# A change to a kernel

A Trainium2 kernel in raw Bass. Each change is traced through the code before it is run; then its result is given, and at the end why.

## The inputs

From the reference program:

~~~python
D_MODEL = 1024
BATCH = 1
SEQ = 512
DEPTH = 1
DEC_BATCH = 8
DEC_SEQ = 4
PAST_LEN = 2048
PAGE_SIZE = 128
HEAD_DIM = 64
N_Q_HEADS = 16
N_KV_HEADS = 2
GQA_GROUP = N_Q_HEADS // N_KV_HEADS
WINDOW = 128
ROPE_THETA = 10000.0
POOL_WIDTH = D_MODEL
POOL_WINDOWS = (2, 4, 8, 16)
N_POOL_GROUPS = len(POOL_WINDOWS)
POOL_GROUP_WIDTH = POOL_WIDTH // N_POOL_GROUPS
POOL_STATE_LEN = max(POOL_WINDOWS) - 1
N_EXPERT_GROUPS = 4
EXPERTS_PER_GROUP = 8
N_EXPERTS = N_EXPERT_GROUPS * EXPERTS_PER_GROUP
TOP_K_INNER = 2
D_EXPERT = 512
MOE_BLOCK = 128
RMS_EPS = 1e-6
Q_W = N_Q_HEADS * HEAD_DIM
KV_W = N_KV_HEADS * HEAD_DIM
OFF_K = Q_W
OFF_V = OFF_K + KV_W
OFF_U = OFF_V + KV_W
OFF_GA = OFF_U + POOL_WIDTH
OFF_GP = OFF_GA + D_MODEL
IN_W = OFF_GP + D_MODEL
kernel_name = 'hybrid_swa_sink_pool_hmoe_step'
_drawn_inputs = setup_inputs
def setup_inputs(seed: int = 0) -> dict:
    key = jax.random.key(seed)
    ks = jax.random.split(key, 24)
    L = DEPTH
    C = POOL_GROUP_WIDTH
    nrm = lambda k, shape, scale: jax.random.normal(k, shape, jnp.float32) * scale
    return {
        'x_prompt': nrm(ks[0], (BATCH, SEQ, D_MODEL), 1.0),
        'x_sample': nrm(ks[1], (DEC_BATCH, DEC_SEQ, D_MODEL), 1.0),
        'cache_k': nrm(ks[2], (L, DEC_BATCH, WINDOW, N_KV_HEADS, HEAD_DIM), 1.0),
        'cache_v': nrm(ks[3], (L, DEC_BATCH, WINDOW, N_KV_HEADS, HEAD_DIM), 1.0),
        'state_pool': nrm(ks[4], (L, DEC_BATCH, POOL_STATE_LEN, POOL_WIDTH), 1.0),
        'norm_mix_g': 1.0 + nrm(ks[5], (L, D_MODEL), 0.05),
        'w_in': nrm(ks[6], (L, D_MODEL, IN_W), D_MODEL ** -0.5),
        'q_norm_g': 1.0 + nrm(ks[7], (L, HEAD_DIM), 0.05),
        'k_norm_g': 1.0 + nrm(ks[8], (L, HEAD_DIM), 0.05),
        'attn_sinks': nrm(ks[9], (L, N_Q_HEADS), 1.0),
        'w_attn_branch': nrm(ks[10], (L, Q_W, D_MODEL), Q_W ** -0.5),
        'pool_mix_w': nrm(ks[11], (L, N_POOL_GROUPS, C, C), C ** -0.5),
        'pool_scale': 1.0 + nrm(ks[12], (L, POOL_WIDTH), 0.1),
        'w_pool_branch': nrm(ks[13], (L, POOL_WIDTH, D_MODEL), POOL_WIDTH ** -0.5),
        'w_out': nrm(ks[14], (L, D_MODEL, D_MODEL), D_MODEL ** -0.5),
        'norm_ffn_g': 1.0 + nrm(ks[15], (L, D_MODEL), 0.05),
        'w_route_group': nrm(ks[16], (L, D_MODEL, N_EXPERT_GROUPS), D_MODEL ** -0.5),
        'b_route_group': nrm(ks[17], (L, N_EXPERT_GROUPS), 0.01),
        'w_route_expert': nrm(ks[18], (L, D_MODEL, N_EXPERTS), D_MODEL ** -0.5),
        'b_route_expert': nrm(ks[19], (L, N_EXPERTS), 0.01),
        'w_expert_gate': nrm(ks[20], (L, N_EXPERTS, D_MODEL, D_EXPERT), D_MODEL ** -0.5),
        'w_expert_up': nrm(ks[21], (L, N_EXPERTS, D_MODEL, D_EXPERT), D_MODEL ** -0.5),
        'w_expert_down': nrm(ks[22], (L, N_EXPERTS, D_EXPERT, D_MODEL), D_EXPERT ** -0.5),
    }
def setup_inputs(seed=0):
    import zlib
    import numpy as np
    out = dict(_drawn_inputs(seed))
    spreads = {}
    factors = {'q_norm_g': 3.873, 'attn_sinks': 4.606, 'b_route_group': 6.363, 'b_route_expert': 5.149}
    for name, (base, spread) in spreads.items():
        noise = np.random.default_rng([zlib.crc32(name.encode()), seed]).standard_normal(out[name].shape)
        drawn = base * np.exp(spread * noise) if base else spread * noise
        out[name] = __import__('jax').numpy.asarray(drawn.astype(out[name].dtype))
    for name, factor in factors.items():
        out[name] = (out[name] * factor).astype(out[name].dtype)
    return out
~~~

## The kernel

This version passes the check below. Parts that the changes do not touch are left out, as marked.

~~~python
from contextlib import ExitStack
import numpy as np
import concourse.bass as bass
from concourse import mybir
ALU = mybir.AluOpType
ACT = mybir.ActivationFunctionType
AX_X = mybir.AxisListType.X
F32 = mybir.dt.float32
BF16 = mybir.dt.bfloat16
U32 = mybir.dt.uint32
I32 = mybir.dt.int32
P = 128
D = 1024
KD = D // P
SEQ = 512
DEC_B, DEC_S = 8, 4
DEC = DEC_B * DEC_S
T = SEQ + DEC
NT = 5
ROWS = [P, P, P, P, DEC]
# ... lines 21 to 23 left out
NKV, NI = 2, 8
# ... lines 25 to 30 left out
NG, EG = 4, 8
NE = NG * EG
DE = 512
JX, JH = D // P, DE // P
C = 64
# ... lines 36 to 38 left out
N_CHUNK = 10
BIAS = 4096
# ... lines 41 to 43 left out
NEVER = -3.0e38
ORDER = [4, 0, 1, 2, 3]
# ... lines 46 to 48 left out
CONST = {}
# ... lines 50 to 53 left out
    CONST[_name] = (_at, _n)
    _at += _n
NCONST = _at
NFIRST = CONST["dec_mask"][0]
def constants():
# ... lines 59 to 64 left out
    for row in range(P):
        bb, s = row // 64, row % DEC_S
        for g in range(4):
            m[row, g, s + 1:128] = 0
            first = 128 + (2 * g + bb) * DEC_S
# ... lines 70 to 92 left out
def expert_at(e):
    return (e % NG) * EG + e // NG
# ... lines 95 to 98 left out
def build(nc, a, o):
    with ExitStack() as ctx:
# ... lines 101 to 104 left out
        const = sb("const", [P, NCONST])
# ... lines 106 to 122 left out
        def split(v, shape):
            if len(shape) == 1:
                return v
            names = "abcd"[:len(shape)]
            return v.rearrange(f"p ({' '.join(names)}) -> p {' '.join(names)}", **dict(zip(names, shape)))
        def area(at, *shape):
            n = int(np.prod(shape))
            assert at + n <= ARENA
            return split(arena[:, at:at + n], shape)
# ... lines 132 to 167 left out
        kcT = area(7616, DEC_B, P + DEC)
        vc_rows = area(8896, DEC_B, P)
        probs = [area(at, 2048) for at in (11968, 23936)]
# ... lines 171 to 176 stand in the diff
        split_dec = area(SPLITS + 3 * 3 * D // 2, D // 2).bitcast(BF16)
        last_rows = area(49280, D)
        x_halves = [area(at, 512) for at in (13888, 14400, 50304)]
        rest = area(50816, 512)
        pick = area(12288, 2, NT, 3, NE)
        hit = area(13248, 2, NT, C)
        w_route = area(14912, KD, NG + NE)
        x2T = [area(51328 + 512 * c, 4, P) for c in range(2)]
        dec_x2T = area(51328, KD, DEC)
        SCRATCH, SCRATCH_END = 52352, 52608
        hot = split(area(52608, 2 * (NT - 1) * C // 2).bitcast(BF16), (2, NT - 1, C))
# ... lines 188 to 195 stand in the diff
        hid = silu = area(14912, DE)[0:C, :]
        hid_words = CONST["cos"][0] + NE * 8 + NOV * NE
        hidT = [area(SCRATCH, JH, C), split(const[:, hid_words:hid_words + JH * C], (JH, C))]
        part_logits = split(const[:, CONST["before"][0]:CONST["before"][0] + (NT - 1) * (NG + NE)], (NT - 1, NG + NE))
        one_hot_bf = sb("one_hot_bf", [P, NT, NE], BF16)
        mark = sb("mark", [P, NT, NE])
# ... lines 202 to 216 left out
        ps = ctx.enter_context(nc.psum_tensor("ps", [P, 8, 512], F32))
        def cc(name, *shape):
            at, n = CONST[name]
            return split(const[:, at:at + n], shape or (n,))
        x2_rows = nc.dram_tensor("x2_rows", (T, D), F32, kind="Internal").ap()
        ident = cc("ident")
# ... lines 223 to 257 left out
        unit_merged = sem("unit_merged")
# ... lines 259 to 261 left out
        zeros_set = sem("zeros_set")
# ... lines 263 to 289 left out
        out_ready = sem("out_ready")
        x2_ready = sem("x2_ready")
        ssq2_ready = sem("ssq2_ready")
# ... lines 293 to 295 left out
        turned = sem("turned")
        x2T_taken = sem("x2T_taken")
        x2T_last = sem("x2T_last")
# ... lines 299 to 303 left out
        gexp_ready = sem("gexp_ready")
        choice_ready = sem("choice_ready")
        count_ready = sem("count_ready")
        hit_ready = sem("hit_ready")
# ... lines 308 to 311 left out
        half_moved = [sem(f"half_moved{b}") for b in range(4)]
        last_written = sem("last_written")
        item_ready = sem("item_ready")
        chunk_in = [sem(f"chunk_in{s}") for s in range(N_CHUNK)]
# ... lines 316 to 318 left out
        parts_taken = sem("parts_taken")
        lower_ready = sem("lower_ready")
        hot_ready = sem("hot_ready")
        picked = sem("picked")
# ... lines 323 to 327 left out
        ga_used = sem("ga_used")
        first_pieces = sem("first_pieces")
        gu_ready = sem("gu_ready")
# ... lines 331 to 368 left out
        def blocks(n):
            at = entry_words(entry(n))
# ... lines 371 to 391 left out
        def take_probsT(eng, copy, k):
            eng.wait_ge(pT_ready, k + 1)
            above(eng, o_ready, turns[k][0])
            copy(probsT[k % 4], ps[:, 4 - 4 * (k % 2), :]).then_inc(pT_taken[k % 2], 1)
        at = [SCRATCH]
        def take(*shape):
            n = int(np.prod(shape))
            at[0] += n
            assert at[0] <= SCRATCH_END
            return area(at[0] - n, *shape)
        logits = take(NG + NE)
# ... lines 403 to 409 stand in the diff
        def half_no(j, c):
            return 0 if j == 0 else (NT - 1) * c + j
# ... lines 412 to 415 left out
        def out_bank(h):
            return h % 4
        LAST = 2 * NT - 2
        def x_half(h):
            return last_rows[:, h // LAST * 512:(h // LAST + 1) * 512] if h % 4 == 0 else x_halves[(h - 1) % 4]
# ... lines 421 to 424 left out
        SPLIT_HALVES = [h for h in range(LAST) if h == 0 or h % 4]
# ... lines 426 to 435 left out
        SELECTED = [e for e in range(NE) if e not in GATHERED]
# ... lines 437 to 441 left out
        def up_no(e, h):
            return h if e == 0 else 3 * NE - 3 + h if e == NE - 1 else 3 * e - 1 + h
# ... lines 444 to 446 left out
        for e in range(NE):
            chunk_of[up_no(e, 0)], chunk_of[up_no(e, 1)], chunk_of[down_no(e)] = (0, e), (1, e), (2, e)
        def w_up(n):
            return area(CHUNK_AT[n % N_CHUNK], JX // 2, 2, DE)
# ... lines 451 to 466 stand in the diff
            eng.wait_ge(last_written, 32)
            eng.wait_ge(dec_written, 32)
        block = ctx.enter_context(nc.Block())
        @block.sync
        def _(sp):
# ... lines 472 to 481 left out
            sp.dma_start(const[:, 0:NFIRST], a["const"][:, 0:NFIRST]).then_inc(ident_in, 16)
# ... lines 483 to 492 left out
            sp.dma_start(const[:, NFIRST:], a["const"][:, NFIRST:]).then_inc(const_in, 16)
# ... lines 494 to 521 left out
            sp.wait_ge(unit_merged, 4)
            sp.wait_ge(kv_out, 16 * 6)
            sp.wait_ge(nu_out, 16 * 3)
            for kk in range(2):
                sp.dma_start(w_out[kk], a["w_out"][kk]).then_inc(wo_in, 16)
            sp.dma_start(w_route[:, :, 0:NG], k_major(a["w_group"])).then_inc(route_in, 16)
            sp.dma_start(w_route[:, :, NG:], k_major(a["w_expert"])).then_inc(route_in, 16)
            sp.dma_start(g_ffn[:], a["g_ffn"]).then_inc(route_in, 16)
            sp.dma_start(x_dec[0:DEC, :], a["x"][SEQ:, :]).then_inc(x_dec_in, 16)
            for h in range(1, 5):
                sp.dma_start(x_half(h), half_cols(a["x"], h)).then_inc(half_in[h - 1], 16)
            sp.dma_start(x_half(LAST), half_cols(a["x"], LAST)).then_inc(last_half_in, 16)
            def load_chunk(n):
                part, e = chunk_of[n]
                if part < 2:
# ... lines 537 to 564 stand in the diff
                    for j in range(JX // 2):
                        sp.dma_start(w_up(n)[:, j], a["w_gu"][expert_at(NE - 1), 1][:, j]).then_inc(last_up[j], 16)
                elif n == down_no(NE - 1):
                    for j in range(JH):
                        sp.dma_start(w_down(n)[:, j, :], a["w_ed"][expert_at(NE - 1)][:, j, :]).then_inc(last_down[j], 16)
# ... lines 570 to 574 left out
            with sp.If(n_item > 0):
                with sp.Fori(0, n_item) as i:
                    expert = sp.value_load(item_i[0:1, bass.ds(i, 1)], min_val=0, max_val=NE - 1)
                    for h in range(2):
                        sp.dma_start(w_up(h), a["w_gu"][bass.ds(expert, 1), h].squeeze(0)).then_inc(chunk_in[h], 16)
                    sp.dma_start(w_down(2), a["w_ed"][bass.ds(expert, 1)].squeeze(0)).then_inc(chunk_in[2], 16)
# ... lines 581 to 585 left out
        def _(pool):
            pool.memset(eps[:], EPS).then_inc(zeros_set, 1)
            pool.wait_ge(zeros_set, 1)
            pool.memset(ones_f, 1.0).then_inc(zeros_set, 1)
            for q in range(1, 4):
                pool.wait_ge(zeros_set, q + 1)
                pool.memset(v_rows[32 * q:32 * q + 32, 4, :], 0.0).then_inc(zeros_set, 1)
            pool.wait_ge(zeros_set, 5)
# ... lines 594 to 604 left out
            pool.memset(uT[:, :, 0:UP], 0.0).then_inc(zeros_set, 1)
            pool.wait_ge(c12_act, 4)
            pool.wait_ge(c21_taken, 4)
            pool.dma_start(o["up_T"], uT[:, :, UP + SEQ - UP:UP + SEQ]).then_inc(nu_out, 16)
            pool.tensor_copy(split(u_decT.rearrange("p k n -> p (k n)"), (KD, DEC_B, DEC_S)),
# ... lines 610 to 616 stand in the diff
            for h in range(1, LAST):
                pool.wait_ge(x2_ready, h + 1)
                pool.dma_start(half_cols(x2_rows, h), x_half(h)).then_inc(half_moved[(h - 1) % 4], 16)
                pool.dma_start(half_cols(o["y"], h), x_half(h)).then_inc(half_moved[(h - 1) % 4], 16)
                if 1 < h < 5:
                    pool.wait_ge(half_moved[h - 2], 32)
                    pool.wait_ge(turned, h)
                    pool.wait_ge(ssq2_ready, h)
                    pool.wait_ge(parts_taken, h)
                    pool.wait_ge(rest_ready, h)
                    pool.dma_start(x_half(h + 3), half_cols(a["x"], h + 3)).then_inc(half_moved[h - 2], 16)
# ... lines 628 to 632 left out
            def gather_x(e):
                pool.indirect_dma_start(
                    out=x_rows[e % 2][0:C, :], out_offset=None, in_=x2_rows,
                    in_offset=bass.IndirectOffsetOnAxis(ap=list_i[:, e:e + 1], axis=0),
# ... lines 637 to 643 stand in the diff
                    gather_x(e + 4)
                if e < 0:
                    continue
# ... lines 647 to 664 left out
        def _(act):
            def copy(out, in_):
                return act.activation(out, in_, ACT.Copy)
            act.wait_ge(zeros_set, 1)
# ... lines 669 to 676 left out
            for n in range(3 * NT):
                u, t = n // NT, tile_of[n]
                r, s, bank = ROWS[t], n % 2, 4 + n % 4
# ... lines 680 to 693 left out
                elif u == 0:
                    act.wait_ge(zeros_set, 5)
                    for v in range(NKV):
                        rows = slice(64 + 32 * v, 96 + 32 * v)
# ... lines 698 to 719 left out
            def take_c12(n):
                m, bank = tiles_of(n)[0], banks(n)[0]
# ... lines 722 to 836 left out
            def square(h):
# ... lines 838 to 847 left out
                ins.then_inc(ssq2_ready, 1)
            def root2(j):
                t = ORDER[j]
                r = ROWS[t]
                act.wait_ge(ssq2_ready, last_half(j) + 1)
                act.wait_ge(half_ms_ready, j + 1)
                act.activation(stat[0:r, 1, t:t + 1], ssq[0:r, 1, t:t + 1], ACT.Sqrt, bias=half_ms[0:r, t:t + 1], scale=1.0 / D)\
                   .then_inc(root2_ready, 1)
            def take_turned(h):
                act.wait_ge(turned, h + 1)
                above(act, logit_ready, h - 1)
                if h == 0:
                    copy(dec_x2T, split(ps[:, 4, 0:KD * DEC], (KD, DEC))).then_inc(x2T_taken, 1)
                    return
                copy(x2T[(h - 1) % 2], split(ps[:, 4, :], (4, P))).then_inc(x2T_taken, 1)
            def take_parts(h):
# ... lines 864 to 868 left out
                for x, left, upper, middle, lower in split_parts(h):
                    ins = copy(middle, high_words(left))
                ins.then_inc(parts_taken, 1)
            square(0)
            root2(0)
            take_turned(0)
# ... lines 875 to 889 stand in the diff
            def do_silu(e, s, scale):
                act.wait_ge(gu_ready, e + 1)
                if isinstance(e, int) and e == 0:
# ... lines 893 to 896 left out
            def take_y(e, s, turn):
# ... lines 898 to 900 left out
                copy(y_rows[s][0:C, 512:1024], ps[64:64 + C, 6 + s, :]).then_inc(y_taken[1], 1)
            def stage_x(turn, free, bank=0, s=None):
                act.wait_ge(picked, turn + 1)
                above(act, xe_ready, free)
                copy(x_picked[turn % 2 if s is None else s], ps[:, bank, :]).then_inc(x_staged, 1)
            def stage(e):
# ... lines 907 to 912 stand in the diff
            do_silu(1, 1, root_of(1))
            if 2 in SELECTED:
# ... lines 915 to 936 left out
                    take_hidT(i + NE, 0)
                    take_y(i + NE, 0, i + NE // 2)
# ... lines 939 to 948 stand in the diff
                return v.unsqueeze(1).to_broadcast((v.shape[0], n, v.shape[1]))
            tt, ts, stt = dve.tensor_tensor, dve.tensor_scalar, dve.scalar_tensor_tensor
            dve.wait_ge(g_in, 16)
            def gained(t):
                r, at = ROWS[t], t * P
                dve.wait_ge(xT_in[t], 16)
                tt(hU[:, :, at:at + r], x_cols[t], over(g_mix[:], r), ALU.mult).then_inc(hT_ready, 1)
# ... lines 956 to 959 left out
            tt(hU[:, 0:4, 0:P], x_cols[0][:, 0:4], over(g_mix[:, 0:4], P), ALU.mult).then_inc(hT_first, 1)
            dve.wait_ge(xT_rest, 16)
            tt(hU[:, 4:8, 0:P], x_cols[0][:, 4:8], over(g_mix[:, 4:8], P), ALU.mult).then_inc(hT_ready, 1)
# ... lines 963 to 985 left out
                dve.tensor_copy(before_bf, cc("before"))
# ... lines 987 to 992 left out
            def scale_hT(t):
                r, at = ROWS[t], t * P
# ... lines 995 to 1008 left out
            def take_rotT(n):
                u, t = n // NT, tile_of[n]
                r, at = ROWS[t], t * P
# ... lines 1012 to 1274 left out
            def add_out(j, c):
# ... lines 1276 to 1282 left out
                else:
# ... lines 1284 to 1287 left out
                    else:
                        dve.wait_ge(half_moved[(h - 1) % 4], 48)
                    ins = tt(x_half(h), ps[:, out_bank(h), :], x_half(h), ALU.add)
                ins.then_inc(x2_ready, 1)
            def split_half(h):
# ... lines 1293 to 1301 left out
                ins.then_inc(lower_ready, 1)
            def half_mean(j):
                t = ORDER[j]
                r = ROWS[t]
                dve.wait_ge(ssq2_ready, half_no(j, 0) + 1)
                ts(half_ms[0:r, t:t + 1], ssq[0:r, 0, t:t + 1], 1.0 / D, EPS, ALU.mult, ALU.add).then_inc(half_ms_ready, 1)
            def inverse2(j):
                t = ORDER[j]
                r = ROWS[t]
                dve.wait_ge(root2_ready, j + 1)
                dve.reciprocal(stat[0:r, 2, t:t + 1], stat[0:r, 1, t:t + 1]).then_inc(rstd2_ready, 1)
# ... lines 1313 to 1324 stand in the diff
                    base = part_logits[0:r, t, :]
                    link(stt(base, base, stat[0:r, 2, t:t + 1], r_bias[0:r, :], ALU.mult, ALU.add))
                dve.wait_ge(logit_ready, last_half(j) + 1)
                stt(lg, ps[0:r, 6, t * 36:(t + 1) * 36], stat[0:r, 2, t:t + 1], base, ALU.mult, ALU.add)\
                    .then_inc(logits_taken, 1)
                dve.wait_ge(logits_taken, j + 1)
                link(dve.tensor_reduce(gm, gl, AX_X, ALU.max))
                link(stt(g_t, gl, gm, g_rank, ALU.is_equal, ALU.mult))
# ... lines 1333 to 1359 stand in the diff
                    .then_inc(hot_ready, 1)
            def hot_places(e, turn, s):
                dve.wait_ge(picked, turn - 1)
                one_hots(s, mark[:, :, e:e + 1] if isinstance(e, int) else mark[:, :, bass.ds(e, 1)])
            def hits(j):
# ... lines 1365 to 1370 stand in the diff
                if j == 0:
# ... lines 1372 to 1378 stand in the diff
            tt(w_route, w_route, over(g_ffn[:], NG + NE), ALU.mult).then_inc(route_scaled, 1)
            dve.memset(rank[:], 0.0)
            link(dve.memset(mark[:], 0.0))
            dve.memset(pick[:, :, NT - 1], 0.0)
            dve.memset(g_diff, 0.0)
            link(dve.memset(e_diff, 0.0))
# ... lines 1385 to 1388 left out
            for j in range(1, NT):
                add_out(j, 0)
                if j < NT - 1:
                    split_half(half_no(j, 0))
# ... lines 1393 to 1398 stand in the diff
                add_out(j, 1)
                if j == 1:
                    dve.wait_ge(logit_ready, NT)
                    dve.tensor_copy(part_logits, split(ps[:, 6, 36 * NT:36 * (2 * NT - 1)], (NT - 1, NG + NE))).then_inc(first_logits, 1)
                    dve.wait_ge(first_logits, 1)
# ... lines 1404 to 1415 stand in the diff
                link(dve.memset(cum[1][:, 0:NE], 0.0))
                link(dve.tensor_copy(cum[0][:, NE:], v))
                n, s = 1, 0
# ... lines 1419 to 1421 left out
                link(tt(out, cum[s][:, NE:], v, ALU.subtract))
            def take_x(e, s):
                dve.wait_ge(xe_ready, e + 1)
                tt(xT[s], split(ps[:, x_bank(s), :], (JX, C)), over(g_ffn[:], C), ALU.mult).then_inc(xe_taken, 1)
# ... lines 1426 to 1436 left out
            def step(e, k, half, first=0, more=0, last=False):
                s = k % 2
                if not last and k + 1 + first in SELECTED:
                    turn = SELECTED.index(k + 1 + first)
# ... lines 1441 to 1448 left out
            def item_tables():
                at = [CONST["before"][0]]
                def take(*shape):
                    n = int(np.prod(shape))
                    at[0] += n
                    return split(const[:, at[0] - n:at[0]], shape)
                more, before, base = (take(NE) for _ in range(3))
# ... lines 1456 to 1459 left out
            def first_items():
                more, before, base, cums, steps, total = item_tables()
# ... lines 1462 to 1467 left out
            def last_items():
                more, before, base, cums, steps, total = item_tables()
# ... lines 1470 to 1565 left out
        def _(pe):
# ... lines 1567 to 1679 left out
            def scores(i):
# ... lines 1681 to 1696 left out
                for j in range(4):
                    for v in range(NKV):
                        rows = slice(64 * v, 64 * v + 64)
# ... lines 1700 to 1702 left out
            def probsT_turn(k):
# ... lines 1704 to 1709 left out
                for j in range(4):
                    if i == DECODE:
                        rows = d_probs[:, 2 * kb + j // 2, (j % 2) * P:(j % 2 + 1) * P]
                    else:
                        rows = split(probs[(i + 1) % 2][:, 0:8 * w], (NKV, 4, w))[:, v, j, kb * P:(kb + 1) * P]
                    ins = transpose(ps[:, 4 - 4 * (k % 2), j * P:(j + 1) * P], rows, ident)
                ins.then_inc(pT_ready, 1)
            def mixed_values(i):
                above(pe, o_taken, i)
                if i == DECODE:
                    for g in range(4):
# ... lines 1721 to 1723 left out
                        for v in range(NKV):
                            rows = slice(64 * v, 64 * v + 64)
                            mm(split(ps[rows, 5, 64 * g:64 * g + 64], (2, 32)), v_rows[:, 4, rows],
                               split(fresh, (2, 64))[:, :, 32 * v:32 * v + 32], start=True, stop=False)
                            for bb in range(2):
                                b, at = 2 * g + bb, 32 * (2 * bb + v)
# ... lines 1730 to 1734 left out
                for kb in range(len(tiles)):
                    for v in range(NKV):
                        k, rows = first_turn[i] + v * len(tiles) + kb, slice(64 * v, 64 * v + 64)
# ... lines 1738 to 1788 left out
            def dec_out():
                for k in range(KD):
                    if k == KD - 2:
                        pe.wait_ge(unit_merged, 8)
                    for q in range(4):
                        ins = mm(ps[DEC * q:DEC * (q + 1), 0, 0:D // 4], merged[:, k, SEQ:], w_out[q // 2][:, k, q % 2 * 256:(q % 2 + 1) * 256],
                                 start=k == 0, stop=k == KD - 1)
                ins.then_inc(out_ready, 1)
            def half_out(h, ks):
                j, c = half_of(h)
                t = ORDER[j]
# ... lines 1800 to 1807 stand in the diff
                pe.wait_ge(x2_ready, h + 1)
                above(pe, x2T_taken, h)
                if h == 0:
                    for k in range(KD):
# ... lines 1812 to 1825 stand in the diff
                above(pe, logits_taken, j if c == 1 else 1)
                if h >= NT:
                    pe.wait_ge(first_logits, 1)
                at = 36 * t if c == 1 else 36 * (NT + t)
                ks = range(KD) if h == 0 else range(4 * c, 4 * c + 4)
                for k in ks:
                    rows = dec_x2T[:, k, :] if h == 0 else x2T[(h - 1) % 2][:, k % 4, :]
                    ins = mm(ps[0:ROWS[t], 6, at:at + 36], rows, w_route[:, k, :], start=k == ks[0],
                             stop=k == ks[-1])
                ins.then_inc(logit_ready, 1)
            def tile_ranks(j):
                t = ORDER[j]
                above(pe, hit_ready, j)
                mm(ps[0:ROWS[t], 7, t * NE:(t + 1) * NE], ones_bf[0:1, 0:ROWS[t]], first_place[:], start=True, stop=False)
                for i in range(j):
                    mm(ps[0:ROWS[t], 7, t * NE:(t + 1) * NE], ones_bf[0:ROWS[ORDER[i]], 0:ROWS[t]],
                       one_hot_bf[0:ROWS[ORDER[i]], ORDER[i], :], start=False, stop=False)
                pe.wait_ge(choice_ready, j + 1)
                mm(ps[0:ROWS[t], 7, t * NE:(t + 1) * NE], before_bf[0:ROWS[t], 0:ROWS[t]], one_hot_bf[0:ROWS[t], t, :],
                   start=False, stop=True).then_inc(rank_ready, 1)
            def tile_list(j):
                t = ORDER[j]
                r = ROWS[t]
                pe.wait_ge(hit_ready, j + 1)
                for c in range(2):
                    ins = mm(ps[0:C, 5, 0:NE], hit[0:r, c, t, :], pick[0:r, c, t, 0, :], start=j == 0 and c == 0,
                             stop=j == NT - 1 and c == 1)
                if j == NT - 1:
                    ins.then_inc(list_ready, 1)
            pe.wait_ge(wo_in, 32)
            pe.wait_ge(unit_merged, 7)
# ... lines 1857 to 1869 left out
            def select(s, js, bank=0):
                for j in js:
                    t = ORDER[j]
                    for j, n in SELECT[j]:
                        r = 3 * DEC if j == 0 else P
                        rows = split_dec if j == 0 else split_rows[:, t, n, :] if j < NT - 1 else last_rows
                        places = hot[:, s, j, :] if j < NT - 1 else hot_last[:, s, :]
                        for c in range(2):
# ... lines 1878 to 1901 stand in the diff
                        r = ROWS[t]
                        ins = mm(out, hit[0:r, c, t, :], pick[0:r, c, t, first:first + n, :],
                                 start=c == 0 and t == 0, stop=c == 1 and t == NT - 1)
# ... lines 1905 to 1913 left out
            def turn_gathered(e, s):
                pe.wait_ge(x_full[s], 16 * len([g for g in GATHERED if g <= e and g % 2 == s]))
                rows, own = split(x_rows[s], (JX, P)), slice(64 * s, 64 * s + C)
# ... lines 1917 to 1924 left out
            def gate_up(e, s, n, more):
                pe.wait_ge(xe_taken, e + 1)
                for h, used in enumerate((ga_used, gu_ready)):
                    pieces = h == 1 and isinstance(e, int) and e == NE - 1
                    if not pieces:
                        pe.wait_ge(chunk_in[(n + h) % N_CHUNK], chunk_landed(n + h) + more[h])
                    w = w_up(n + h)
                    for jj in range(JX // 2):
# ... lines 1933 to 1941 stand in the diff
                before_transposing(hid_ready, e + 1)
                rows, own = split(hid, (JH, P)), slice(0, C)
                for j in range(JH):
                    ins = transpose(ps[:, 4, (s * JH + j) * C:(s * JH + j + 1) * C], rows[:, j, :], ident[own, own])
                ins.then_inc(hidT_ready, 1)
            def down(e, s, n, more, between=None):
                pieces = isinstance(e, int) and e == NE - 1
                pe.wait_ge(hidT_taken, e + 1)
                if not pieces:
                    pe.wait_ge(chunk_in[n % N_CHUNK], chunk_landed(n) + more)
                for q in range(2):
                    above(pe, y_taken[q], e - 1)
                for j in range(JH):
                    if between is not None and j == JH // 2:
                        turn_rows(between)
                    if pieces:
                        pe.wait_ge(last_down[j], 16)
                    for q in range(2):
                        ins = mm(ps[64 * q:64 * q + C, 6 + s, :], hidT[s][:, j, :], w_down(n)[:, j, 512 * q:512 * q + 512],
# ... lines 1961 to 1969 stand in the diff
            list_rows(ps[0:C, 4, 0:2 * NE], 1, 2)
            gate_up(1, 1, up_no(1, 0), (0, 0))
# ... lines 1972 to 1979 left out
            for e in range(2, NE):
# ... lines 1981 to 1984 left out
                gate_up(e, s, up_no(e, 0), (0, 0))
                if e < NE - 1:
                    if e + 1 in SELECTED:
                        select_rows(SELECTED.index(e + 1), SELECTED.index(e + 1) % 2)
                    down(e - 1, 1 - s, down_no(e - 1), 0, e + 1)
# ... lines 1990 to 1996 stand in the diff
                with pe.Fori(0, n_item) as i:
                    pe.wait_ge(hit_ready, i + (NT + 2))
# ... lines 1999 to 2005 stand in the diff
           w_attn_branch, pool_mix_w, pool_scale, w_pool_branch, w_out, norm_ffn_g, w_route_group,
           b_route_group, w_route_expert, b_route_expert, w_expert_gate, w_expert_up, w_expert_down):
# ... lines 2008 to 2057 left out
~~~

## The check

Each version is built for the chip and then run in the instruction-level simulator with its race detector on. The run must end, and the outputs must be finite and agree with the reference within bounds. A version can fail by a data race, a semaphore race, a deadlock, NaN or inf, wrong values, a read of memory that it has not written, or a refusal by the build. The simulator fills memory that was never written with NaN and refuses most reads of bytes that still belong to an earlier tile.

## Change 1, to the kernel above

~~~diff
--- before.py
+++ after.py
@@ -171,6 +171,7 @@
         probsT = [area(at, 512) for at in (14016, 14528, 25984, 26496)]
         d_probs = area(23936, 4, 256)
         w_out = [area(4096 * c, KD, 512) for c in range(2)]
+        last_merged = area(52992, KD, P)
         x_dec = const[:, CONST["cos"][0]:CONST["cos"][0] + D]
         SPLITS = 44160
         split_rows = split(area(SPLITS, 3 * 3 * D // 2).bitcast(BF16), (3, 3, D))
@@ -188,8 +189,9 @@
         hot_last = area(52864, 2, C)
         mark_tmp = area(52992, NT, NE)
         x_rows = [area(52992, D)[64 * s:64 * s + C, :] for s in range(2)]
-        CHUNK_AT = [8192] + [19584 + 4096 * c for c in range(6)] + [0, 4096, 15488]
+        CHUNK_AT = [8192] + [19584 + 4096 * c for c in range(6)] + [0, 15488, 4096]
         EARLY = 7
+        apart = {2: area(50304, 2, DE), 3: area(52992, 2, DE)}
         x_picked = [area(51328 + 512 * s, 512) for s in range(2)]
         y_rows = [area(50304, D)[64 * s:64 * s + C, :] for s in range(2)]
         xT = [area(13888 + s * 512, JX, C) for s in range(2)]
@@ -403,7 +405,11 @@
         g_tmp, g_pen = take(NG), take(NG)
         allowed, e_tmp = take(NG, EG), take(NG, EG)
         wide = take(2, NE)
-        g_max, g_best, e_max1, e_best1, e_max2, e_best2 = (take(1) for _ in range(6))
+        g_max, g_best, e_best1, e_best2 = (take(1) for _ in range(4))
+        spare = CONST["before"][0] + (NT - 1) * (NG + NE)
+        top = const[:, spare:spare + 8]
+        chosen = const[:, spare + 8:spare + 9]
+        e_tmp2 = split(const[:, spare + 9:spare + 9 + NE], (NG, EG))
         g_diff, g_exp = take(NT, NG), take(NT, NG)
         e_diff, e_exp = take(NT), take(NT)
         g_share, w_first, w_second = (take(NT) for _ in range(3))
@@ -451,16 +457,15 @@
         def w_down(n):
             return area(CHUNK_AT[n % N_CHUNK], JH, D)
         PIECES = 4
-        def in_pieces(n):
-            return N_CHUNK <= n < N_CHUNK + 2
         def chunk_landed(n):
-            return 16 * (n // N_CHUNK + 1) + (16 * (PIECES - 1) if n >= N_CHUNK and in_pieces(n % N_CHUNK + N_CHUNK) else 0)
-        def piece(n, q):
-            rows = area(CHUNK_AT[n % N_CHUNK], PIECES, 4096 // PIECES)[:, q]
+            extra = 3 if n % N_CHUNK == 0 else 1 if n % N_CHUNK == 1 and n > N_CHUNK else 0
+            return 16 * (n // N_CHUNK + 1 + extra)
+        def pieces(n, first, last):
+            rows = area(CHUNK_AT[n % N_CHUNK], PIECES, 4096 // PIECES)[:, first:last]
             part, e = chunk_of[n]
             if part < 2:
-                return rows, a["w_gu"][expert_at(e), part][:, q].rearrange("p u n -> p (u n)")
-            return rows, a["w_ed"][expert_at(e)][:, q]
+                return rows, a["w_gu"][expert_at(e), part][:, first:last].rearrange("p q u n -> p q (u n)")
+            return rows, a["w_ed"][expert_at(e)][:, first:last]
         def base_written(eng):
             for b in range(4):
                 eng.wait_ge(half_moved[b], 80 if b < 3 else 32)
@@ -537,28 +542,44 @@
                     sp.dma_start(w_up(n), a["w_gu"][expert_at(e), part]).then_inc(chunk_in[n % N_CHUNK], 16)
                 else:
                     sp.dma_start(w_down(n), a["w_ed"][expert_at(e)]).then_inc(chunk_in[n % N_CHUNK], 16)
-            load_chunk(0)
+            rows, source = pieces(0, 0, 2)
+            sp.dma_start(rows, source).then_inc(chunk_in[0], 16)
+            rows, source = pieces(N_CHUNK, 2, PIECES)
+            sp.dma_start(rows, source).then_inc(chunk_in[0], 16)
             sp.wait_ge(unit_merged, 8)
             for n in range(1, EARLY):
                 load_chunk(n)
             sp.wait_ge(out_ready, half_no(NT - 1, 0) + 1)
             load_chunk(EARLY)
+            sp.wait_ge(out_ready, LAST)
+            load_chunk(EARLY + 1)
+            sp.wait_ge(half_moved[2], 80)
+            sp.wait_ge(turned, LAST)
+            sp.wait_ge(ssq2_ready, LAST)
+            sp.wait_ge(parts_taken, len(SPLIT_HALVES))
+            sp.wait_ge(lower_ready, len(SPLIT_HALVES))
+            sp.dma_start(apart[2], a["w_gu"][expert_at(0), 0][:, 2]).then_inc(chunk_in[0], 16)
             sp.wait_ge(out_ready, LAST + 1)
-            load_chunk(EARLY + 1)
+            sp.dma_start(apart[3], a["w_gu"][expert_at(0), 0][:, 3]).then_inc(chunk_in[0], 16)
+            load_chunk(N_CHUNK - 1)
             sp.wait_ge(x2_ready, LAST + 1)
             sp.dma_start(half_cols(x2_rows, LAST), x_half(LAST)).then_inc(last_written, 16)
             sp.dma_start(half_cols(o["y"], LAST), x_half(LAST)).then_inc(last_written, 16)
-            load_chunk(N_CHUNK - 1)
             for n in range(N_CHUNK, 3 * NE):
                 part, e = chunk_of[n - N_CHUNK]
-                if in_pieces(n):
-                    for q in range(PIECES):
-                        if q < PIECES - 1:
-                            sp.wait_ge(first_pieces, part * (PIECES - 1) + q + 1)
+                if n == N_CHUNK:
+                    sp.wait_ge(first_pieces, 1)
+                    rows, source = pieces(n, 0, 2)
+                    sp.dma_start(rows, source).then_inc(chunk_in[0], 16)
+                    continue
+                if n == N_CHUNK + 1:
+                    for q in range(2):
+                        if q == 0:
+                            sp.wait_ge(first_pieces, 2)
                         else:
-                            sp.wait_ge((ga_used, gu_ready)[part], 1)
-                        rows, source = piece(n, q)
-                        sp.dma_start(rows, source).then_inc(chunk_in[n % N_CHUNK], 16)
+                            sp.wait_ge(gu_ready, 1)
+                        rows, source = pieces(n, 2 * q, 2 * q + 2)
+                        sp.dma_start(rows, source).then_inc(chunk_in[1], 16)
                     continue
                 sp.wait_ge((ga_used, gu_ready, dn_ready)[part], e + 1)
                 if n == up_no(NE - 1, 1):
@@ -610,7 +631,6 @@
                              uT[:, :, UP + SEQ:].rearrange("p k (b u) -> p k b u", b=DEC_B)[:, :, :, UP:]).then_inc(zeros_set, 1)
             pool.wait_ge(zeros_set, 7)
             pool.dma_start(o["us_T"], u_decT).then_inc(nu_out, 16)
-            pool.memset(area(52992, D), 0.0).then_inc(zeros_set, 1)
             pool.wait_ge(x2_ready, 1)
             pool.dma_start(x2_rows[SEQ:, :], x_dec[0:DEC, :]).then_inc(dec_written, 16)
             pool.dma_start(o["y"][SEQ:, :], x_dec[0:DEC, :]).then_inc(dec_written, 16)
@@ -637,7 +657,7 @@
                     bounds_check=T - 1, oob_is_err=False).then_inc(x_full[e % 2], 16)
             base_written(pool)
             pool.wait_ge(rows_listed, 1)
-            pool.wait_ge(zeros_set, 8)
+            pool.wait_ge(ga_used, 1)
             for e in range(-2, NE):
                 if e + 4 in GATHERED:
                     above(pool, xe_ready, max([g + 1 for g in GATHERED if g < e + 4 and g % 2 == e % 2], default=0))
@@ -875,15 +895,19 @@
             take_parts(0)
             for h in range(1, LAST + 1):
                 square(h)
-                if h >= NT:
+                if h >= NT and h < LAST:
                     root2(h - NT + 1)
                 if h < LAST:
                     take_turned(h)
                 if h in SPLIT_HALVES:
                     take_parts(h)
-            act.wait_ge(choice_ready, NT)
-            act.activation(g_exp, g_diff, ACT.Exp)
-            act.activation(e_exp, e_diff, ACT.Exp).then_inc(gexp_ready, 1)
+                if h == 1:
+                    act.wait_ge(unit_merged, 8)
+                    copy(last_merged, merged[:, :, ORDER[NT - 1] * P:(ORDER[NT - 1] + 1) * P])
+                if h == LAST:
+                    act.wait_ge(turned, LAST + 1)
+                    copy(x2T[1][:, 2:4], split(ps[:, 2, 0:256], (2, P))).then_inc(x2T_taken, 1)
+                    root2(NT - 1)
             def take_hidT(e, s):
                 act.wait_ge(hidT_ready, e + 1)
                 copy(hidT[s], split(ps[:, 4, s * JH * C:(s + 1) * JH * C], (JH, C))).then_inc(hidT_taken, 1)
@@ -907,6 +931,9 @@
                 turn = SELECTED.index(e)
                 stage_x(turn, SELECTED[turn - 2] + 1)
             stage_x(0, 0)
+            act.wait_ge(hit_ready, NT)
+            act.activation(g_exp, g_diff, ACT.Exp)
+            act.activation(e_exp, e_diff, ACT.Exp).then_inc(gexp_ready, 1)
             stage_x(1, 0, 3)
             do_silu(0, 0, root_of(0))
             take_hidT(0, 0)
@@ -939,10 +966,14 @@
         @block.vector
         def _(dve):
             own = [0]
-            def link(ins):
+            def post(ins):
                 own[0] += 1
                 ins.then_inc(dve_own, 1)
+            def settle():
                 dve.wait_ge(dve_own, own[0])
+            def link(ins):
+                post(ins)
+                settle()
             def over(v, n):
                 return v.unsqueeze(2).to_broadcast((v.shape[0], v.shape[1], n))
             def across(v, n):
@@ -1313,12 +1344,12 @@
             def choice(j):
                 t = ORDER[j]
                 r = ROWS[t]
-                lg, g_t, pen, allow, e_t = (v[0:r] for v in (logits, g_tmp, g_pen, allowed, e_tmp))
-                gm, gb, m1, b1, m2, b2 = (v[0:r, :] for v in (g_max, g_best, e_max1, e_best1, e_max2, e_best2))
+                lg, g_t, pen, allow, e_t, e_t2 = (v[0:r] for v in (logits, g_tmp, g_pen, allowed, e_tmp, e_tmp2))
+                gm, gb, b1, b2 = (v[0:r, :] for v in (g_max, g_best, e_best1, e_best2))
                 gl, el = lg[:, 0:NG], split(lg[:, NG:], (NG, EG))
                 g_rank, e_rank = cc("group_rank")[0:r, :], split(cc("expert_rank")[0:r, :], (NG, EG))
                 hots = [pick[0:r, c, t, 1, :].rearrange("p (e g) -> p g e", g=NG) for c in range(2)]
-                flat_allow, flat_e = (v.rearrange("p g e -> p (g e)") for v in (allow, e_t))
+                flat_allow, flat_e, flat_e2 = (v.rearrange("p g e -> p (g e)") for v in (allow, e_t, e_t2))
                 dve.wait_ge(rstd2_ready, j + 1)
                 base = r_bias[0:r, :]
                 if j > 0:
@@ -1333,27 +1364,33 @@
                 link(dve.tensor_reduce(gb, g_t, AX_X, ALU.max))
                 link(ts(pen, g_t, gb, NEVER, ALU.not_equal, ALU.mult))
                 link(tt(allow, el, over(pen, EG), ALU.add))
-                link(dve.tensor_reduce(m1, flat_allow, AX_X, ALU.max))
-                link(stt(e_t, allow, m1, e_rank, ALU.is_equal, ALU.mult))
+                link(dve.max(top[0:r, :], flat_allow))
+                stt(e_t, allow, top[0:r, 0:1], e_rank, ALU.is_equal, ALU.mult)
+                link(stt(e_t2, allow, top[0:r, 1:2], e_rank, ALU.is_equal, ALU.mult))
                 link(dve.tensor_reduce(b1, flat_e, AX_X, ALU.max))
-                ts(hots[0], e_t, b1, None, ALU.is_equal)
                 side = split(cc("side"), (EG, NG)).rearrange("p e g -> p g e")[0:r]
                 sided = [side_hot[0:r, c, :].rearrange("p (e g) -> p g e", g=NG) for c in range(2)]
-                link(stt(sided[0], e_t, b1, side, ALU.is_equal, ALU.mult))
-                link(stt(allow, hots[0], NEVER, allow, ALU.mult, ALU.add))
-                link(dve.tensor_reduce(m2, flat_allow, AX_X, ALU.max))
-                link(stt(e_t, allow, m2, e_rank, ALU.is_equal, ALU.mult))
-                link(dve.tensor_reduce(b2, flat_e, AX_X, ALU.max))
-                ts(hots[1], e_t, b2, None, ALU.is_equal)
-                link(stt(sided[1], e_t, b2, side, ALU.is_equal, ALU.mult))
-                ts(g_diff[0:r, t, :], gl, gm, None, ALU.subtract)
-                tt(e_diff[0:r, t:t + 1], m2, m1, ALU.subtract)
+                post(stt(e_t2, e_t, b1, e_t2, ALU.not_equal, ALU.mult))
+                stt(sided[0], e_t, b1, side, ALU.is_equal, ALU.mult)
+                settle()
+                link(dve.tensor_reduce(b2, flat_e2, AX_X, ALU.max))
+                link(stt(sided[1], e_t2, b2, side, ALU.is_equal, ALU.mult))
                 tt(one_hot_bf[0:r, t, :], side_hot[0:r, 0, :], side_hot[0:r, 1, :], ALU.add).then_inc(choice_ready, 1)
+                ts(hots[0], e_t, b1, None, ALU.is_equal)
+                link(ts(hots[1], e_t2, b2, None, ALU.is_equal))
+            def after_choice(j):
+                t = ORDER[j]
+                r = ROWS[t]
+                ts(g_diff[0:r, t, :], logits[0:r, 0:NG], g_max[0:r, :], None, ALU.subtract)
+                tt(e_diff[0:r, t:t + 1], top[0:r, 1:2], top[0:r, 0:1], ALU.subtract)
                 ts(pick[0:r, :, t, 0, :], pick[0:r, :, t, 1, :], cc("token")[0:r, t:t + 1], None, ALU.mult)
                 ts(pick[0:r, :, t, 2, :], pick[0:r, :, t, 1, :], stat[0:r, 2, t:t + 1], None, ALU.mult)
             def first_hots(j):
-                out = hot[:, :, j, :] if j < NT - 1 else hot_last
-                tt(out, across(cc("place"), 2), over(mark[:, j, 0:2], C), ALU.is_equal).then_inc(hot_ready, 1)
+                tt(hot[:, :, j, :], across(cc("place"), 2), over(mark[:, j, 0:2], C), ALU.is_equal).then_inc(hot_ready, 1)
+            def last_hots(c):
+                t = ORDER[NT - 1]
+                stt(hot_last[:, c, :], cc("place"), ps[:, 7, t * NE + c:t * NE + c + 1], chosen.to_broadcast((P, C)),
+                    ALU.subtract, ALU.is_equal).then_inc(hot_ready, 1)
             def one_hots(s, marks):
                 tt(hot[:, s], across(cc("place"), NT - 1), marks[:, 0:NT - 1].to_broadcast((P, NT - 1, C)), ALU.is_equal)
                 tt(hot_last[:, s:s + 1, :], across(cc("place"), 1), marks[:, NT - 1:].to_broadcast((P, 1, C)), ALU.is_equal)\
@@ -1365,6 +1402,8 @@
                 t = ORDER[j]
                 r = ROWS[t]
                 dve.wait_ge(rank_ready, j + 1)
+                if j == NT - 1:
+                    last_hots(0)
                 link(stt(wide[0:r], across(ps[0:r, 7, t * NE:(t + 1) * NE], 2), float(BIAS), pick[0:r, :, t, 1, :],
                          ALU.add, ALU.mult))
                 link(tt(mark[0:r, j, :], wide[0:r, 0], wide[0:r, 1], ALU.add))
@@ -1372,7 +1411,11 @@
                     for n in range(1, 3):
                         ins = dve.tensor_copy(mark[n * DEC:(n + 1) * DEC, 0, :], mark[0:DEC, 0, :])
                     link(ins)
-                first_hots(j)
+                if j < NT - 1:
+                    first_hots(j)
+                else:
+                    tt(hot_last[:, 1:2, :], across(cc("place"), 1), over(mark[:, j, 1:2], C), ALU.is_equal).then_inc(hot_ready, 1)
+                    after_choice(j)
                 link(dve.tensor_reduce(rank[0:r, :, t], wide[0:r], AX_X, ALU.add))
                 tt(hit[0:r, :, t, :], across(cc("place")[0:r, :], 2), over(rank[0:r, :, t], C), ALU.is_equal).then_inc(hit_ready, 1)
             dve.wait_ge(route_in, 48)
@@ -1393,6 +1436,7 @@
                 half_mean(j)
                 if j == 1:
                     choice(0)
+                    after_choice(0)
                 if j == 3:
                     hits(0)
             for j in range(1, NT):
@@ -1404,12 +1448,18 @@
                 if j < NT - 1:
                     split_half(half_no(j, 1))
                 if j == NT - 1:
+                    after_choice(j - 1)
                     dve.wait_ge(turned, last_half(j) + 1)
-                    dve.tensor_copy(x2T[1], split(ps[:, 4, :], (4, P))).then_inc(x2T_last, 1)
+                    dve.tensor_copy(x2T[1][:, 0:2], split(ps[:, 4, 0:256], (2, P))).then_inc(x2T_last, 1)
+                    hits(j - 1)
                 inverse2(j)
-                if j > 1:
+                if 1 < j < NT - 1:
                     hits(j - 1)
                 choice(j)
+                if j < NT - 2:
+                    after_choice(j)
+            link(tt(chosen, pick[:, 0, ORDER[NT - 1], 1, 0:1], pick[:, 1, ORDER[NT - 1], 1, 0:1], ALU.add))
+            link(ts(chosen, chosen, float(BIAS), None, ALU.mult))
             hits(NT - 1)
             def exclusive_sum(out, v, cum):
                 link(dve.memset(cum[0][:, 0:NE], 0.0))
@@ -1800,8 +1850,8 @@
                 if ks[0] == 0:
                     above(pe, ssq2_ready, h - 3)
                 for k in ks:
-                    ins = mm(ps[:, out_bank(h), :], merged[:, k, t * P:(t + 1) * P], w_out[c][:, k, :],
-                             start=k == 0, stop=k == KD - 1)
+                    rows = merged[:, k, t * P:(t + 1) * P] if h < LAST else last_merged[:, k, :]
+                    ins = mm(ps[:, out_bank(h), :], rows, w_out[c][:, k, :], start=k == 0, stop=k == KD - 1)
                 if ks[-1] == KD - 1:
                     ins.then_inc(out_ready, 1)
             def turn(h):
@@ -1812,14 +1862,14 @@
                         ins = transpose(ps[:, 4, k * DEC:(k + 1) * DEC], x_dec[0:DEC, k * P:(k + 1) * P], ident[0:DEC, 0:DEC])
                 else:
                     for k in range(4):
-                        ins = transpose(ps[:, 4, k * P:(k + 1) * P], x_half(h)[:, k * P:(k + 1) * P], ident)
+                        bank, at = (4, k) if h < LAST or k < 2 else (2, k - 2)
+                        ins = transpose(ps[:, bank, at * P:(at + 1) * P], x_half(h)[:, k * P:(k + 1) * P], ident)
                 ins.then_inc(turned, 1)
             def route(h):
                 if h == 0:
                     pe.wait_ge(route_scaled, 1)
-                if h < 2 * NT - 2:
-                    pe.wait_ge(x2T_taken, h + 1)
-                else:
+                pe.wait_ge(x2T_taken, h + 1)
+                if h == LAST:
                     pe.wait_ge(x2T_last, 1)
                 j, c = half_of(h)
                 t = ORDER[j]
@@ -1878,24 +1928,30 @@
                             ins = mm(ps[64 * c:64 * c + C, bank, :], places[0:r], rows[0:r, c * 512:(c + 1) * 512],
                                      start=j == 0, stop=j == NT - 1)
                 return ins
+            def select_first(s, j):
+                pe.wait_ge(hot_ready, j + 1 if j < NT - 1 else NT + s)
+                return select(s, (j,), 3 * s)
             def select_rows(turn, s):
-                pe.wait_ge(hot_ready, turn + NT - 1)
+                pe.wait_ge(hot_ready, turn + NT)
                 pe.wait_ge(x_staged, turn)
                 select(s, range(NT)).then_inc(picked, 1)
-            turn(2 * NT - 2)
-            tile_ranks(NT - 2)
-            route(2 * NT - 2)
-            tile_list(NT - 2)
-            pe.wait_ge(hot_ready, NT - 1)
             pe.wait_ge(parts_taken, len(SPLIT_HALVES))
             pe.wait_ge(lower_ready, len(SPLIT_HALVES))
+            pe.wait_ge(ssq2_ready, LAST)
+            select_first(1, 0)
+            turn(LAST)
+            tile_ranks(NT - 2)
+            select_first(1, 1)
+            route(LAST)
             pe.wait_ge(ssq2_ready, LAST + 1)
-            select(0, range(NT - 1))
-            select(1, range(NT - 2), 3)
+            for j in range(NT - 2):
+                select_first(0, j)
+            tile_list(NT - 2)
+            select_first(0, NT - 2)
+            select_first(1, 2)
             tile_ranks(NT - 1)
-            pe.wait_ge(hot_ready, NT)
-            select(0, (NT - 1,)).then_inc(picked, 1)
-            select(1, (NT - 2,), 3)
+            select_first(0, NT - 1).then_inc(picked, 1)
+            select_first(1, NT - 2)
             def list_rows(out, first, n):
                 for c in range(2):
                     for t in range(NT):
@@ -1933,9 +1989,10 @@
                         if pieces:
                             pe.wait_ge(last_up[jj], 16)
                         j = h * (JX // 2) + jj
-                        mm(ps[0:C, 2 + s, :], xT[s][:, j, :], w[:, jj, 1, :], start=j == 0, stop=j == JX - 1)
-                        ins = mm(ps[64:64 + C, 2 + s, :], xT[s][:, j, :], w[:, jj, 0, :], start=j == 0, stop=j == JX - 1)
-                        if isinstance(e, int) and e == 0 and jj < PIECES - 1:
+                        up_gate = apart[jj] if isinstance(e, int) and e == 0 and h == 0 and jj in apart else w[:, jj]
+                        mm(ps[0:C, 2 + s, :], xT[s][:, j, :], up_gate[:, 1, :], start=j == 0, stop=j == JX - 1)
+                        ins = mm(ps[64:64 + C, 2 + s, :], xT[s][:, j, :], up_gate[:, 0, :], start=j == 0, stop=j == JX - 1)
+                        if isinstance(e, int) and e == 0 and jj == 1:
                             ins.then_inc(first_pieces, 1)
                     ins.then_inc(used, 1)
             def turn_hid(e, s):
@@ -1961,9 +2018,9 @@
                                  start=j == 0, stop=j == JH - 1)
                 ins.then_inc(dn_ready, 1)
             turn_rows(0)
-            select(1, (NT - 1,), 3).then_inc(picked, 1)
+            select_first(1, NT - 1).then_inc(picked, 1)
+            gate_up(0, 0, up_no(0, 0), (0, 0))
             tile_list(NT - 1)
-            gate_up(0, 0, up_no(0, 0), (0, 0))
             pe.wait_ge(rows_listed, 1)
             turn_rows(1)
             pe.wait_ge(hit_ready, NT + 1)
@@ -1990,7 +2047,6 @@
             turn_hid(NE - 1, 1)
             down(NE - 1, 1, down_no(NE - 1), 0)
             filled = -(-3 * NE // N_CHUNK)
-            assert not in_pieces(2 + N_CHUNK)
             pe.wait_ge(item_ready, 1)
             n_item = pe.value_load(n_item_i[0:1, 0:1], min_val=0, max_val=NOV)
             with pe.If(n_item > 0):
@@ -1999,7 +2055,7 @@
                     list_rows(ps[0:C, 0, 0:3 * NE], 0, 3)
                     select_rows(i + N_SELECTED, 0)
                     turn_x(0, i + N_SELECTED, 0)
-                    gate_up(i + NE, 0, 0, [i * 16 + 16 * (filled + PIECES - 1)] * 2)
+                    gate_up(i + NE, 0, 0, [i * 16 + 16 * filled, i * 16 + 16 * (filled + 1)])
                     turn_hid(i + NE, 0)
                     down(i + NE, 0, 2, i * 16 + 16 * filled)
 def kernel(x_prompt, x_sample, cache_k, cache_v, state_pool, norm_mix_g, w_in, q_norm_g, k_norm_g, attn_sinks,
~~~

### Trace

1. Hunks in diff order.
- `last_merged` takes words 52992..54016.
- `CHUNK_AT` swaps slots 8 and 9; `apart` takes 50304..51328 and 52992..54016.
- Scratch loses two words; `top`, `chosen`, `e_tmp2` go to const words `before`+144..+185.
- `chunk_landed` and `pieces` get new counts. SP splits chunk 0, reorders loads 8 and 9, and loads chunks 10 and 11 in parts.
- Pool loses the memset of 52992 and waits on `ga_used` instead.
- ACT copies `last_merged`, takes half of the last turn from bank 2, and issues the exps later.
- DVE gets `post`/`settle`, `dve.max`, `after_choice`, `last_hots`, and moved `hits`.
- PE reads `last_merged`, uses bank 2, `select_first` and `apart`, and runs `gate_up(0)` before `tile_list(NT - 1)`.
- Item loop counts change.

2. Do the `chunk_in[0]` counts agree? Chunk 0 is followed by four DMAs: two at the start, `apart[2]`, `apart[3]`, 64 in all. `chunk_landed(0)` = 16*(0+1+3) = 64. Chunk 10 adds one DMA, 80 = 16*(1+1+3). Chunk 90 gives 208. The item loop waits 64+160 = 224 for i=0, one DMA more. The fifth DMA waits `first_pieces` 1, which follows PE's own wait for 64, so no other increment can meet that wait.

3. Slot 1: chunk 1 gives 16, chunk 11 adds 32 for 48 = 16*(2+1), chunk 91 gives 176. The item wait is 16+16*11 = 192. Slot 2: 160, then 176. Both agree.

4. `first_pieces` rises at jj==1 for h=0 and h=1. SP waits 1 before overwriting words 8192..10240, 2 for the first half of slot 1, and `gu_ready` 1 for its second half. The second half of slot 0 already holds chunk 10's upper rows, and PE never reads it for expert 0, because jj 2 and 3 come from `apart`. Chunk 10 is (2, expert 2), if `down_no` fills the numbers that `up_no` leaves free; `pieces` covers either part. Shapes [P,2,1024] match, and each `apart` entry is [P,2,512], as `w[:, jj]` is.

5. May `apart[2]` overwrite 50304..51328, which holds `x_halves[2]` and `rest`? Half 3 gives `half_moved[2]` 32, the reload 48, half 7 gives 80. Also awaited are `turned` 8, `ssq2_ready` 8, and both split semaphores at 7, the length of `SPLIT_HALVES` (0,1,2,3,5,6,7). Half 8 lies in `last_rows` and is not split. The later user `y_rows` follows `down`, which PE issues after `gate_up(0)`. That closes it.

6. `last_merged`: ACT writes it after `take_parts(1)`, having waited `unit_merged` 8. PE reads it in `half_out(8)` behind `above(pe, ssq2_ready, h - 3)`, that is 5, so `square(4)` has completed. ACT is strict FIFO and `square(4)` comes later on that queue than the copy. Chunk 8 now lands at 15488 after `out_ready` 8; half 7 was held behind `ssq2_ready` 4, also past the copy. The address of `merged` is left out; if it lies there, all its readers are done. Chunk 9 at 4096 (`w_out[1]`) waits `out_ready` 9.

7. `apart[3]` over `last_merged`: it waits `out_ready` 9, after the last read. Gathers over `apart[3]` wait `ga_used` 1, placed on the last matmul of h=0. Does losing the memset leave NaN in rows that `oob_is_err=False` skips? `apart[3]` fills all 128 partitions and 1024 words with finite weights before the gathers. `mark_tmp` aliases this space and its uses are left out.

8. `choice`: `dve.max` gives eight sorted maxima of 32 contiguous values. Without a tie `e_t2` holds the second's rank and `e_t` is 0 there, so `not_equal` keeps it. With a tie both hold equal marks, `b1` is removed, and the other rank remains. This matches the old masking. The second maximum stays inside the allowed group of 8.

9. Does any DVE read lack a wait? The Trainium skill's vector page warns that DRAIN does not make a same-engine read-after-write safe. `e_t` is followed by a linked `e_t2`; `b1` is read after its own link. The posted `e_t2` is settled before `flat_e2` is reduced, and `sided[0]` precedes the linked `sided[1]` before the sum. `hots` are linked before `after_choice` and `chosen` read them. Each holds, given in-order completion on that queue.

10. `logits`, `g_max` and `top` must survive until `after_choice`. It runs directly for j=0,1,2; for j=3 it runs at j=4 before `choice(4)`; for j=4 inside `hits(4)`. Every `pick` row 0 is thus written before the matching `hit_ready`, and `tile_list` waits for that.

11. `last_hots(0)`: (place − rank) == BIAS*chosen, against place == (rank+BIAS)*chosen before. Small integers are exact in fp32. With chosen 0 a match needs place == rank, which ranks of at most some hundreds cannot give if places start at BIAS; the table is left out. The PSUM pointer scalar is legal and does not count as a tensor input. `hot_last` is fp32, as is `last_rows`.

12. `hot_ready`: four from tiles 0..3, then two, total 6. `select_first(0,4)` waits 5, `select_first(1,4)` waits 6, and turn 2 waits 2+5 = 7. PE groups cover j=0..4 in order, in bank 0 and bank 3.

13. Banks: bank 3 was `out_bank(7)`; `lower_ready` 7 and `ssq2_ready` 8 free it. Bank 2 was half 6, free likewise. Bank 0 waits `ssq2_ready` 9. ACT reads bank 2 and DVE bank 4 after `turned` 9; `route(8)` waits `x2T_taken` 9 and `x2T_last`, so `gate_up(0)` finds bank 2 free. Bank 7: `tile_ranks(4)` waits `hit_ready` 4, after `hits(3)` has read it.

14. Is there a cycle at j=4? DVE waits `turned` 9, then `rank_ready` 4. PE's preceding waits need `split_half(7)`, `square(7)`, `add_out(4,1)`, `hits(2)` and `choice(3)`, all earlier. ACT's copy needs only `turned` 9; `root2(4)` follows, then `inverse2(4)`. `choice(4)` waits `logit_ready` 9, from `route(8)`, whose inputs come before. The exps wait `hit_ready` 5 behind `picked` 1, which needs `hot_ready` 5. No cycle appears.

15. `gate_up(0)` now precedes `tile_list(4)` and needs `xe_taken` 1. A cycle would arise only if DVE waited `list_ready` before `take_x(0)`; those lines are left out, so this is not a finding. Pool waits `rows_listed`, then `ga_used`; PE needs neither for `gate_up(0)`.

16. Const words `before`+144..+185 lie past `part_logits`. `item_tables` takes three runs of 32 and then further tables from the same start, so this stretch is dead at least by then. The layout earlier is unseen. `top`, `chosen` and `e_tmp2` use it only from `choice(0)` on.

17. Weighing: every printed count, bank and alias closes. The riskiest new access is `apart[3]`, sharing words with `last_merged` and `x_rows`; `sp.wait_ge(out_ready, LAST + 1)` and `pool.wait_ge(ga_used, 1)` close it. What remains is unseen: the const layout, `mark_tmp`, and DVE's order around `take_x(0)`. The forecast is a pass.

Verdict before the run: it passes the check (chance of passing: 79 in 100).

### Result

The version passed the check. It also gave the right result on a Trainium2 chip.

## Why change 1 passed

A near version failed with a data race:

~~~text
PsumBankConflict: PSUM bank conflict (core 0): Activation READ(ps) and the earlier DVE READ(ps) both use PSUM bank 4, partitions 0-31, and nothing orders them: the earlier instruction is DVE instruction #696 and engine Activation is only synchronized with DVE instructions through #691.
Prior Instruction I-3361 : DVE TensorCopy wait:S[turned]>=9 out=[dt.float32@arena_set+51840:[[54016, 128], [1, 256]]] in=[dt.float32@ps_set+2048:[[4096, 128], [1, 256]]]  update:S[x2T_last]++1
[cut]
~~~

From that version to this one (the hunks that bear on the fault; 4 others are left out):

~~~diff
--- before.py
+++ after.py
@@ -907,5 +907,5 @@
                 if h == LAST:
                     act.wait_ge(turned, LAST + 1)
-                    copy(x2T[1][:, 2:4], split(ps[:, 4, 256:512], (2, P))).then_inc(x2T_taken, 1)
+                    copy(x2T[1][:, 2:4], split(ps[:, 2, 0:256], (2, P))).then_inc(x2T_taken, 1)
                     root2(NT - 1)
             def take_hidT(e, s):
@@ -1863,5 +1863,6 @@
                 else:
                     for k in range(4):
-                        ins = transpose(ps[:, 4, k * P:(k + 1) * P], x_half(h)[:, k * P:(k + 1) * P], ident)
+                        bank, at = (4, k) if h < LAST or k < 2 else (2, k - 2)
+                        ins = transpose(ps[:, bank, at * P:(at + 1) * P], x_half(h)[:, k * P:(k + 1) * P], ident)
                 ins.then_inc(turned, 1)
             def route(h):
~~~

The change shares the last turned half between two engines. DVE copies `split(ps[:, 4, 0:256], (2, P))` and ACT copies `split(ps[:, 2, 0:256], (2, P))`. Both start on `turned` 9, and nothing orders one against the other. What keeps this right is the PE line `bank, at = (4, k) if h < LAST or k < 2 else (2, k - 2)`, which puts the last two transposes in bank 2.

The near version transposed all four into bank 4, and ACT read `ps[:, 4, 256:512]`. Its message names that pair: an Activation read and DVE's TensorCopy of 256 columns waiting on `turned`, both in bank 4. That their columns are disjoint is read from the diff, since the part of the message with Activation's columns is cut. The rule is stated by the message and by the Trainium skill's PSUM page: two engines must not access one bank and quadrant together, reads against reads included.

Bank 2 is free by then. Half 6 used it through `out_bank`, and PE waits for `lower_ready` 7, `parts_taken` 7 and `ssq2_ready` 8 before `turn(LAST)`. `route(LAST)` waits for both `x2T_taken` and `x2T_last`, so `gate_up(0)` cannot write bank 2 during ACT's copy. On the chip this version gave the right result. The near version on a chip: not run.

The trace in hindsight. Step 13 decided the case: it put ACT on bank 2, DVE on bank 4, and traced bank 2's earlier and later users. It did not ask what two unordered reads of one bank would do, and step 17 ranked `apart[3]` as the riskiest access instead. Recounted: slot 0 gives 64, 80, 208, then 224; slot 1 gives 16, 48, 176, then 192; `hot_ready` ends at 6 before turn 2 waits 7. Steps 6, 7, 11, 15 and 16 rest partly on left-out lines: the address of `merged`, the uses of `mark_tmp`, the place table, DVE's order around `take_x(0)`, and the const layout. The pass settles those doubts for the simulated inputs.

To carry over. When a change splits one PSUM evacuation between ACT and DVE on the same semaphore, check that the two halves lie in different banks or quadrants, since disjoint columns of one bank and quadrant still conflict even for reads. Then check the new bank's previous readers and next writer.
